# A change to a kernel

A Trainium2 kernel in Tile. Each change is traced through the code before it is run; then its result is given, and at the end why.

## The inputs

From the reference program:

~~~python
D_MODEL = 1024
BATCH = 1
SEQ = 256
DEPTH = 2
CTX_LEN = 256
GRID_W = 64
N_MIXERS = 4
N_MOD = 9
D_FF = 2816
EPS = 1e-6
NEG = -1e30
NA_HEADS = 16
NA_HD = D_MODEL // NA_HEADS
NA_WIN_R = 8
NA_WIN_C = 16
NA_QBLK_C = 16
NA_KBLK_C = NA_QBLK_C + NA_WIN_C
ML_HEADS = 4
ML_HD = D_MODEL // ML_HEADS
ML_CONV = 3
ML_CHUNK = 64
DA_HEADS = 8
DA_HD = D_MODEL // DA_HEADS // 2
DA_QBLK = 128
ROPE_BASE = 10000.0
GLA_HEADS = 4
GLA_DK = D_MODEL // 2 // GLA_HEADS
GLA_DV = D_MODEL // GLA_HEADS
GLA_RANK = 16
GLA_TAU = 16.0
GLA_CHUNK = 64
LAYERS_PER_MIXER = tuple((DEPTH - m + N_MIXERS - 1) // N_MIXERS for m in range(N_MIXERS))
kernel_name = 'hybrid_interleaved_diffusion_block'
_drawn_inputs = setup_inputs
def setup_inputs(seed: int = 0) -> dict:
    key = jax.random.key(seed)
    ks = jax.random.split(key, 32)
    D = D_MODEL
    n_na, n_ml, n_da, n_gla = LAYERS_PER_MIXER
    dk_t = GLA_HEADS * GLA_DK
    def nrm(i, shape, std):
        return std * jax.random.normal(ks[i], shape, jnp.float32)
    def gain(i, shape):
        return 1.0 + nrm(i, shape, 0.02)
    ig_b = nrm(14, (n_ml, 2, 1, ML_HEADS), 0.1)
    fg_b = jax.random.uniform(ks[15], (n_ml, 2, 1, ML_HEADS), jnp.float32, 3.0, 6.0)
    ml_gate_b = jnp.concatenate([ig_b, fg_b], axis=2).reshape(n_ml, 4 * ML_HEADS)
    return {
        'x': nrm(0, (BATCH, SEQ, D), 1.0),
        'c': nrm(1, (BATCH, D), 1.0),
        'ctx': nrm(2, (BATCH, CTX_LEN, D), 1.0),
        'c_ctx': nrm(3, (D,), 1.0),
        'ada_w': nrm(4, (DEPTH, D, N_MOD * D), 0.5 * D ** -0.5),
        'ada_b': nrm(5, (DEPTH, N_MOD * D), 0.01),
        'norm_g': gain(6, (DEPTH, 3, D)),
        'ffn_w13': nrm(7, (DEPTH, 2, D, 2 * D_FF), D ** -0.5),
        'ffn_w2': nrm(8, (DEPTH, 2, D_FF, D), D_FF ** -0.5),
        'final_g': gain(9, (D,)),
        'na_w_kvq': nrm(10, (n_na, D, 3 * D), D ** -0.5),
        'na_rpb': nrm(11, (n_na, NA_HEADS, 2 * NA_WIN_R - 1, 2 * NA_WIN_C - 1), 0.02),
        'na_w_o': nrm(12, (n_na, D, D), D ** -0.5),
        'ml_w_in': nrm(13, (n_ml, D, 4 * D + 4 * ML_HEADS), D ** -0.5),
        'ml_gate_b': ml_gate_b,
        'ml_conv_w': nrm(16, (n_ml, ML_CONV, 2 * D), ML_CONV ** -0.5),
        'ml_norm_g': gain(17, (n_ml, D)),
        'ml_w_o': nrm(18, (n_ml, D, D), D ** -0.5),
        'da_w_kvq': nrm(19, (n_da, D, 3 * D), D ** -0.5),
        'da_lam': nrm(20, (n_da, 4, DA_HD), 0.1),
        'da_norm_g': gain(21, (n_da, D)),
        'da_w_o': nrm(22, (n_da, D, D), D ** -0.5),
        'gla_w_in': nrm(23, (n_gla, D, 2 * dk_t + 2 * D + 2 * GLA_RANK), D ** -0.5),
        'gla_w_gate_up': nrm(24, (n_gla, 2, GLA_RANK, dk_t), GLA_RANK ** -0.5),
        'gla_b_gate': nrm(25, (n_gla, 2, dk_t), 0.1),
        'gla_norm_g': gain(26, (n_gla, D)),
        'gla_w_o': nrm(27, (n_gla, D, D), D ** -0.5),
    }
def setup_inputs(seed=0):
    import zlib
    import numpy as np
    out = dict(_drawn_inputs(seed))
    spreads = {}
    factors = {'ada_b': 4.582,
     'norm_g': 8.0,
     'final_g': 8.099,
     'na_rpb': 64.0,
     'ml_norm_g': 64.0,
     'ml_conv_w': 7.944}
    for name, (base, spread) in spreads.items():
        noise = np.random.default_rng([zlib.crc32(name.encode()), seed]).standard_normal(out[name].shape)
        drawn = base * np.exp(spread * noise) if base else spread * noise
        out[name] = __import__('jax').numpy.asarray(drawn.astype(out[name].dtype))
    for name, factor in factors.items():
        out[name] = (out[name] * factor).astype(out[name].dtype)
    return out
~~~

## The kernel

This version passes the check below. Parts that the changes do not touch are left out, as marked.

~~~python
from contextlib import ExitStack
import numpy as np
import concourse.bass as bass
import concourse.tile as tile
from concourse import mybir
from concourse.masks import make_identity
from concourse._compat import with_exitstack
F32 = mybir.dt.float32
F32R = mybir.dt.float32r
AF = mybir.ActivationFunctionType
ALU = mybir.AluOpType
AX = mybir.AxisListType
P = 128
D = 1024
KD = D // P
NL = 256
NT = 512
DFF = 2816
KF = DFF // P
GROUPS = ((0, 6), (6, 8), (14, 8))
EPS = 1e-6
NEG = -1e30
LAT, CTX = 0, 1
BOTH = (LAT, CTX)
NSPLIT = 4
ML_ORDER = ['q0', 'q1', 'q2', 'o0', 'q3', 'o1', 'g', 'k0', 'v0', 'k1', 'v1', 'k2', 'v2', 'k3', 'v3', 'o2', 'o3']
ML_NORM = 'q1'
HALF = (slice(0, NL), slice(NL, NT))
@with_exitstack
def hybrid_block(ctx: ExitStack, tc: tile.TileContext, h_in, s_in, s_row, ada0, ada, ada_b, norm_g, final_g,
                 w13, w2, na_kq, na_v, na_o, na_b, ml_k, ml_q, ml_v, ml_g, ml_og, ml_gb,
                 ml_cw, ml_ng, ml_o, ml_mask, out):
    nc = tc.nc
    V, S, G, T = nc.vector, nc.scalar, nc.gpsimd, nc.tensor
    const = ctx.enter_context(tc.tile_pool(name="const", bufs=1))
    big = ctx.enter_context(tc.tile_pool(name="big", bufs=1))
    wp = ctx.enter_context(tc.tile_pool(name="wp", bufs=5))
    tmp = ctx.enter_context(tc.tile_pool(name="tmp", bufs=2))
    ps = ctx.enter_context(tc.tile_pool(name="ps", bufs=1, space=bass.MemoryType.PSUM))
    def acc(shape, name):
        return ps.tile(shape, F32, tag="acc", name=name, bufs=4)
    def ps_s(shape, name):
        return ps.tile(shape, F32, tag="s", name=name, bufs=2)
    def ps_t(shape, name):
        return ps.tile(shape, F32, tag="t", name=name, bufs=2)
    h = big.tile([P, KD, NT], F32, name="h")
    a_h = big.tile([P, KD, NT + 8], F32R, name="a_h")
    a_l = big.tile([P, KD, NT + 8], F32R, name="a_l")
    g_h = big.tile([P, KD, NT], F32R, name="g_h")
    g_l = big.tile([P, KD, NT], F32R, name="g_l")
    A = (a_h, a_l)
    GG = (g_h, g_l)
    sv = const.tile([P, KD, 32], F32, name="sv")
    nc.scalar.dma_start(out=sv, in_=s_in)
    for hf in BOTH:
        nc.sync.dma_start(out=h[:, :, HALF[hf]], in_=h_in[hf])
    ab = const.tile([P, 2, 9, KD, 2], F32, name="ab")
    nc.scalar.dma_start(out=ab, in_=ada_b)
    ng = const.tile([P, 2, 3, KD, 2], F32, name="ng")
    nc.scalar.dma_start(out=ng, in_=norm_g)
    fg = const.tile([P, KD], F32, name="fg")
    nc.scalar.dma_start(out=fg, in_=final_g)
    S.activation(out=sv, in_=sv, func=AF.Silu)
    ident = const.tile([P, P], F32, name="ident")
    make_identity(nc, ident)
    ones = const.tile([P, P], F32, name="ones")
    V.memset(ones, 1.0)
    mhalf = const.tile([P, 2], F32, name="mhalf")
    V.memset(mhalf, -0.5)
    mod = [const.tile([P, 9, KD, 2], F32, name=f"mod{i}") for i in range(2)]
    gain = [const.tile([P, 3, KD, 2], F32, name=f"gain{i}") for i in range(2)]
    def quad_load(pool, q):
        us = []
        for kh in range(2):
            u = pool.tile([P, 4, 512], F32, tag="adaw", name=f"adaq{q}_{kh}", bufs=4)
            nc.sync.dma_start(out=u, in_=ada0[q, kh])
            us.append(u)
        return us
    def quad_sum(gt, kh, u):
        for kc in range(4):
            for j in range(4):
                MM(gt[32 * j:32 * j + 32, 0, :], sv[:, 4 * kh + kc, :], u[:, kc, j * P:(j + 1) * P],
                   start=(kh == 0 and kc == 0), stop=(kh == 1 and kc == 3))
    def quad_end(pool, gt, q):
        gs = pool.tile([P, P], F32, tag="gs", name=f"gs{q}", bufs=2)
        V.tensor_copy(out=gs, in_=gt[:, 0, :])
        T.transpose(out=gt[:, 1, :], in_=gs, identity=ident)
        k = slice(2 * q, 2 * q + 2)
        src = gt[:, 1, :].rearrange("p (k m c) -> p k m c", k=2, m=2)[:, :, :, 0:2]
        V.tensor_tensor(out=mod[0][:, 0:2, k, :].rearrange("p m k r -> p k m r"), in0=src,
                        in1=ab[:, 0, 0:2, k, :].rearrange("p m k r -> p k m r"), op=ALU.add)
        V.scalar_tensor_tensor(out=gain[0][:, 0, k, :], in0=mod[0][:, 1, k, :], scalar=1.0, in1=ng[:, 0, 0, k, :],
                               op0=ALU.add, op1=ALU.mult)
    def ada_items(pool, items, bufs):
        sb = pool.tile([P, 2, D], F32, name=f"sb_{items[0][0]}_{items[0][1]}", bufs=1)
        def first():
            nc.sync.dma_start(out=sb, in_=bass.AP(tensor=s_row.tensor, offset=s_row.offset, ap=[[0, P], [1, 2 * D]]))
            S.activation(out=sb, in_=sb, func=AF.Silu)
        def item(li, m, kp, nr):
            u = pool.tile([P, 2, D], F32, tag="adaw", name=f"ada{li}_{m}_{kp}", bufs=bufs)
            nc.sync.dma_start(out=u, in_=ada[li, m, kp])
            for j in range(2):
                for r in range(nr):
                    junk = pool.tile([P, D], F32, tag="junk", name=f"jk{li}_{m}_{kp}_{j}_{r}", bufs=1)
                    V.scalar_tensor_tensor(out=junk, in0=u[:, j, :], scalar=1.0, in1=sb[:, r, :], op0=ALU.mult,
                                           op1=ALU.mult, accum_out=mod[li][:, m, 2 * kp + j, r:r + 1])
            if kp < 3:
                return
            md = mod[li][:, m, :, 0:nr]
            V.tensor_tensor(out=md, in0=md, in1=ab[:, li, m, :, 0:nr], op=ALU.add)
            if m % 3 == 1:
                V.scalar_tensor_tensor(out=gain[li][:, m // 3, :, 0:nr], in0=md, scalar=1.0,
                                       in1=ng[:, li, m // 3, :, 0:nr], op0=ALU.add, op1=ALU.mult)
            if m in (2, 8):
                V.tensor_scalar(out=md, in0=md, scalar1=0.5, scalar2=None, op0=ALU.mult)
        return first, [(lambda i=i: item(*i)) for i in items]
    class Units:
        def __init__(self):
            self.todo, self.ready, self.at, self.raw = [], {}, 0, None
        def plan(self, key, src, n=1024, inner=P):
            self.todo.append((key, src, n, inner))
        def fetch(self):
            if self.raw is None and self.at < len(self.todo):
                key, src, n, c = self.todo[self.at]
                self.raw = wp.tile([P, 2, 1024], F32, tag="raw", name=f"raw_{key}", bufs=2)
                nc.sync.dma_start(out=self.raw[:, 0:src.shape[1], :n], in_=src)
        def load(self):
            if self.at == len(self.todo):
                return
            self.fetch()
            key, src, n, c = self.todo[self.at]
            raw, parts = self.raw, src.shape[1]
            self.at, self.raw = self.at + 1, None
            res = []
            for i in range(parts):
                wh = wp.tile([P, 1024], F32R, tag="wh", name=f"wh_{key}_{i}")
                wl = wp.tile([P, 1024], F32R, tag="wl", name=f"wl_{key}_{i}")
                pins = (S.activation(out=wh[:, :n], in_=raw[:, i, :n], func=AF.Copy),
                        V.tensor_tensor(out=wl[:, :n], in0=raw[:, i, :n], in1=wh[:, :n].bitcast(F32), op=ALU.subtract))
                res.append((wh[:, :n].rearrange("p (k c) -> p k c", c=c),
                            wl[:, :n].rearrange("p (k c) -> p k c", c=c)))
            self.ready[key] = res
            return pins
        def get(self, key, ahead=True):
            while key not in self.ready:
                self.load()
            r = self.ready.pop(key)
            if ahead:
                self.load()
            else:
                self.fetch()
            return r
    units = Units()
    def MM(*args, **kw):
        ins = T.matmul(*args, **kw)
        if in_order:
            tc.keep_in_program_order(ins)
    in_order = []
    def mm3(o, w, x, ks, cols, first=True, last=True):
        ks = list(ks)
        n = 3 * len(ks)
        i = 0
        for k in ks:
            for wi, xi in ((0, 0), (0, 1), (1, 0)):
                MM(o, w[wi][:, k, :], x[xi][:, k, cols], start=(first and i == 0), stop=(last and i == n - 1))
                i += 1
    def spread(main, side):
        done = 0
        for i, f in enumerate(main):
            f()
            while done * len(main) < (i + 1) * len(side):
                side[done]()
                done += 1
    ssq = {}
    def stat(hf, m, tag, apart):
        hm = h[:, m, HALF[hf]]
        if m == 0:
            ssq[hf] = [tmp.tile([P, NL], F32, tag=f"ssq{hf}", name=f"ssq{hf}_{tag}", bufs=1)]
            S.activation(out=ssq[hf][0], in_=hm, func=AF.Square)
            return
        sq = tmp.tile([P, NL], F32, tag="sq", name=f"sq{hf}_{tag}_{m}", bufs=2)
        S.activation(out=sq, in_=hm, func=AF.Square)
        if m == KD - 1 and apart:
            ssq[hf].append(sq)
        else:
            V.tensor_tensor(out=ssq[hf][0], in0=ssq[hf][0], in1=sq, op=ALU.add)
    def rstd_diag(sqs, nfeat, tag):
# ... lines 188 to 191 left out
        ms = tmp.tile([P, 2], F32, tag="ms", name=f"ms_{tag}")
        V.tensor_scalar(out=ms, in0=st, scalar1=1.0 / nfeat, scalar2=EPS, op0=ALU.mult, op1=ALU.add)
        rs = tmp.tile([P, 2], F32, tag="rs", name=f"rs_{tag}")
        G.tensor_tensor(out=rs, in0=ms, in1=mhalf, op=ALU.pow)
        dg = tmp.tile([P, 2, P], F32, tag="dg", name=f"dg_{tag}", bufs=2)
        for i in range(2):
            V.tensor_scalar(out=dg[:, i, :], in0=ident, scalar1=rs[:, i:i + 1], scalar2=None, op0=ALU.mult)
        return dg
    def rstd_rows(dg, tag):
        bc = ps_s([P, NL], f"bc_{tag}")
        MM(bc, ones, dg.rearrange("p i c -> p (i c)"), start=True, stop=True)
        return bc
    def norm_k(li, n, hf, bc, k):
        tag = f"n{li}_{n}_{hf}_{k}"
        sh = mod[li][:, 3 * n, k, hf:hf + 1]
        u = tmp.tile([P, NL], F32, tag="u", name=f"u_{tag}", bufs=3)
        V.scalar_tensor_tensor(out=u, in0=h[:, k, HALF[hf]], scalar=gain[li][:, n, k, hf:hf + 1], in1=bc,
                               op0=ALU.mult, op1=ALU.mult)
        ah = a_h[:, k, HALF[hf]]
        S.activation(out=ah, in_=u, func=AF.Identity, bias=sh)
        V.scalar_tensor_tensor(out=a_l[:, k, HALF[hf]], in0=u, scalar=sh, in1=ah.bitcast(F32),
                               op0=ALU.add, op1=ALU.subtract)
    def norm_begin(li, n, hf):
        dg = rstd_diag(ssq[hf], D, f"n{li}_{n}_{hf}")
        def rest(ks=range(KD), bc=None):
            if bc is None:
                bc = rstd_rows(dg, f"n{li}_{n}_{hf}")
            for k in ks:
                norm_k(li, n, hf, bc, k)
            return bc
        return rest
    deferred = []
    def run_deferred():
        while deferred:
            deferred.pop(0)()
    anchor = [None]
    def residual(po, li, gm, m, hf, tag, do_stat):
        cols = HALF[hf]
        anchor[0] = V.scalar_tensor_tensor(out=h[:, m, cols], in0=po, scalar=mod[li][:, gm, m, hf:hf + 1],
                                           in1=h[:, m, cols], op0=ALU.mult, op1=ALU.add)
        if do_stat:
            stat(hf, m, tag, hf == CTX or do_stat == "end")
    def scaled(li, n, m):
        gn = gain[li][:, n, m, 0:1]
        hm, xh = h[:, m, HALF[LAT]], a_h[:, m, HALF[CTX]]
        S.activation(out=xh, in_=hm, func=AF.Copy, scale=gn)
        V.scalar_tensor_tensor(out=a_l[:, m, HALF[CTX]], in0=hm, scalar=gn, in1=xh.bitcast(F32), op0=ALU.mult,
                               op1=ALU.subtract)
    def out_proj(li, gm, nk, x, key, halves, nxt=None, begun=(), slot=None, raw=False):
        do_stat = nxt is not None
        nsplit = NSPLIT if do_stat and len(halves) == 2 else 0
        late = []
        full = slice(0, NT) if len(halves) == 2 else HALF[LAT]
        nf = full.stop
        for m in range(KD):
            if m < len(begun):
                po, w, k0 = begun[m]
            else:
                if m % 2 == 0:
                    ws = units.get(f"{key}_{m // 2}", not raw or m < KD - 2)
                    if slot:
                        slot()
                elif m == len(begun):
                    ws = begun_unit[0]
                w, k0 = ws[m % 2], 0
                po = None
            if m < KD - nsplit:
                if m == 0 and not begun:
                    begun2 = []
                    for w_ in ws:
                        po = acc([P, nf], f"po_{key}_{len(begun2)}")
                        mm3(po, w_, x, range(nk - 1), full, last=False)
                        begun2.append(po)
                if m < 2 and not begun:
                    po, k0 = begun2[m], nk - 1
                if po is None:
                    po = acc([P, nf], f"po_{key}_{m}")
                mm3(po, w, x, range(k0, nk), full, first=(k0 == 0))
                for hf in halves:
                    residual(po[:, HALF[hf]], li, gm, m, hf, key, do_stat)
                if raw:
                    scaled(*nxt, m)
            else:
                po = acc([P, NL], f"pol_{key}_{m}")
                mm3(po, w, x, range(nk), HALF[LAT])
                residual(po, li, gm, m, LAT, key, do_stat)
                late.append((m, w))
        if not do_stat:
            return
        if not late:
            deferred.append(lambda: norm_begin(*nxt, LAT))
            return
        rest = None
        for i, (m, w) in enumerate(late):
            po = acc([P, NL], f"poc_{key}_{m}")
            mm3(po, w, x, range(nk), HALF[CTX])
            residual(po, li, gm, m, CTX, key, do_stat)
            if i == 0:
                rest = norm_begin(*nxt, LAT)
            if i == 2:
                rest()
        rest = norm_begin(*nxt, CTX)
        deferred.append(rest)
    begun_unit = []
    def ffn_units(f, halves):
        for gi, (j0, nj) in enumerate(GROUPS):
            for j in range(j0, j0 + nj):
                units.plan(f"f{f}u{j}", w13[f, j])
            for mp in range(KD // 2):
                units.plan(f"f{f}g{gi}_{mp}", w2[f][gi][mp], nj * P)
    def ffn(li, fi, halves, items, nxt, first=None):
        f = 2 * li + fi
        gm = 6 * fi + 2
        tag = f"f{f}"
        with tc.tile_pool(name=f"ffn{f}", bufs=2) as fp:
            if items:
                prep, fill = ada_items(fp, items, 4 if first else 2)
            else:
                prep, fill = None, []
            def slot():
                if fill:
                    with tc.issue_after(anchor[0].ins):
                        fill.pop(0)()
            def glu(pg, pu, j, cols, nm):
                nn = cols.stop - cols.start
                sg = fp.tile([P, nn], F32, tag="sg", name=f"sg_{nm}")
                S.activation(out=sg, in_=pg, func=AF.Silu)
                gg = fp.tile([P, nn], F32, tag="gg", name=f"gg_{nm}")
                V.tensor_tensor(out=gg, in0=sg, in1=pu, op=ALU.mult)
                S.activation(out=g_h[:, j, cols], in_=gg, func=AF.Copy)
                anchor[0] = V.tensor_tensor(out=g_l[:, j, cols], in0=gg, in1=g_h[:, j, cols].bitcast(F32),
                                            op=ALU.subtract)
            def pair(ws, cols, nm, nouter, hook=None):
                nn = cols.stop - cols.start
                accs = [[acc([P, nn], f"p{x}_{tag}_{j}_{nm}") for x in "gu"] for j in range(2)]
                for k in range(nouter):
                    if hook:
                        hook(k)
                    for j in range(2):
                        for x in range(2):
                            mm3(accs[j][x], ws[j][x], A, [k], cols, first=(k == 0), last=False)
                for j in range(2):
                    for x in range(2):
                        mm3(accs[j][x], ws[j][x], A, range(nouter, KD), cols, first=(nouter == 0))
                    glu(accs[j][0], accs[j][1], j, cols, f"{tag}_{j}_{nm}")
            def raw_glu(pg, pu, j, bc, nm):
                sh = fp.tile([P, 2], F32, tag="sh", name=f"sh_{nm}")
                ts = []
                for x, pp in enumerate((pg, pu)):
                    V.tensor_copy(out=sh[:, x:x + 1], in_=pp[:, NL:NL + 1])
                    ts.append(fp.tile([P, NL], F32, tag=f"t{x}", name=f"t{x}_{nm}"))
                    V.tensor_tensor(out=ts[x], in0=pp[:, 0:NL], in1=bc, op=ALU.mult)
                S.activation(out=ts[0], in_=ts[0], func=AF.Silu, bias=sh[:, 0:1])
                V.scalar_tensor_tensor(out=ts[1], in0=ts[1], scalar=sh[:, 1:2], in1=ts[0], op0=ALU.add, op1=ALU.mult)
                gh = g_h[:, j, HALF[LAT]]
                S.activation(out=gh, in_=ts[1], func=AF.Copy)
                anchor[0] = V.tensor_tensor(out=g_l[:, j, HALF[LAT]], in0=ts[1], in1=gh.bitcast(F32), op=ALU.subtract)
            def raw_pair():
                cols = slice(NL, NT + 2)
                with tc.issue_after(anchor[0].ins):
                    ws = [units.get(f"{tag}u{j}") for j in range(2)]
                accs = [[acc([P, NL + 2], f"p{x}_{tag}_{j}") for x in "gu"] for j in range(2)]
                for ks in (range(0, 6), range(6, KD)):
                    for x in range(2):
                        mm3(accs[0][x], ws[0][x], A, ks, cols, first=(ks.start == 0), last=(ks.stop == KD))
                rest = deferred.pop()()
                bc = fp.tile([P, NL], F32, name="bc_rows", bufs=1)
                S.activation(out=bc, in_=rest([]), func=AF.Copy)
                for x in range(2):
                    mm3(accs[1][x], ws[1][x], A, range(KD), cols)
                for j in range(2):
                    raw_glu(*accs[j], j, bc, f"{tag}_{j}")
                return bc
            if len(halves) == 1:
                bc = raw_pair()
            elif first:
                hook = first(fp)
                ws = [units.get(f"{tag}u{j}") for j in range(2)]
                pair(ws, slice(0, NT), "a", 6, hook)
            else:
                ws = [units.get(f"{tag}u{j}") for j in range(2)]
                pair(ws, HALF[LAT], "l", 5, lambda k: run_deferred() if k == 3 else None)
                pair(ws, HALF[CTX], "c", 0)
            if prep:
                prep()
            slot()
            slot()
            cols = slice(0, NT) if len(halves) == 2 else slice(NL, NT + 2)
            for gi, (j0, nj) in enumerate(GROUPS):
                for j in range(nj):
                    ju = j0 + j
                    if ju < 2:
                        continue
                    w = units.get(f"{tag}u{ju}")
                    pg = acc([P, cols.stop - cols.start], f"pg_{tag}_{ju}")
                    pu = acc([P, cols.stop - cols.start], f"pu_{tag}_{ju}")
                    mm3(pg, w[0], A, range(KD), cols)
                    mm3(pu, w[1], A, range(KD), cols)
                    if len(halves) == 2:
                        glu(pg, pu, j, cols, f"{tag}_{ju}")
                    else:
                        raw_glu(pg, pu, j, bc, f"{tag}_{ju}")
                    if j < nj - 1:
                        slot()
                last = gi == len(GROUPS) - 1
                if last and nxt is None:
                    tail(fp, li, gm, nj, f"{tag}g{gi}")
                else:
                    out_proj(li, gm, nj, GG, f"{tag}g{gi}", halves, nxt if last else None, slot=None if last else slot)
            while fill:
                slot()
    def tail(fp, li, gm, nk, key):
        for m in range(KD):
            if m % 2 == 0:
                ws = units.get(f"{key}_{m // 2}")
            po = acc([P, NL], f"po_{key}_{m}")
            mm3(po, ws[m % 2], GG, range(nk), HALF[LAT])
            residual(po, li, gm, m, LAT, key, "end")
            S.activation(out=h[:, m, HALF[CTX]], in_=h[:, m, HALF[LAT]], func=AF.Copy, scale=fg[:, m:m + 1])
        bc = rstd_rows(rstd_diag(ssq[LAT], D, "fin"), "fin")
        for x in range(4):
            k = slice(2 * x, 2 * x + 2)
            o = fp.tile([P, 2, NL], F32, tag="fin", name=f"fin{x}", bufs=4)
            V.tensor_tensor(out=o, in0=h[:, k, HALF[CTX]], in1=bc.unsqueeze(1).to_broadcast([P, 2, NL]), op=ALU.mult)
            (nc.sync if x % 2 else nc.scalar).dma_start(out=out[:, k, :], in_=o)
    def na_units():
        for x in ("v0", "v1", 0, 1, 2, "v2", 3, 4, "v3", 5, 6, 7):
            if isinstance(x, int):
                units.plan(f"kq{x}", na_kq[x])
            else:
                units.plan(f"na{x}", na_v[int(x[1])], inner=NL)
        for mp in range(KD // 2):
            units.plan(f"nao_{mp}", na_o[mp])
    def v_tiles(ws, pv, j, tt):
        i = 0
        for k in range(KD):
            w = ws[k // 4]
            for xi, wi in ((0, 0), (0, 1), (1, 0)):
                MM(pv[:, j, :], A[xi][:, k, tt * P:(tt + 1) * P], w[wi][:, k % 4, :],
                         start=(i == 0), stop=(i == 3 * KD - 1))
                i += 1
    def v_steps(pool, key, bufs, vts, vi, split):
        st = {}
        def go(tt):
            if tt == 0:
                st["w"] = units.get(key)
                vts[vi] = [pool.tile([P, 4, NL], F32R if split else F32, tag=f"v{x}", name=f"{key}_{x}", bufs=bufs)
                           for x in range(1 + split)]
            if tt % 2 == 0:
                st["p"] = acc([P, 2, NL], f"{key}_p{tt}")
            v_tiles(st["w"], st["p"], tt % 2, tt)
            if tt % 2:
                vs = [v[:, tt - 1:tt + 1, :] for v in vts[vi]]
                S.activation(out=vs[0], in_=st["p"], func=AF.Copy)
                if split:
                    V.tensor_tensor(out=vs[1], in0=st["p"], in1=vs[0].bitcast(F32), op=ALU.subtract)
        return [(lambda tt=tt: go(tt)) for tt in range(4)]
    def na_layer(li):
        with tc.tile_pool(name="na", bufs=2) as np_:
            vts, qk = {}, {}
            vst = [v_steps(np_, f"nav{i}", 2, vts, i, False) for i in range(4)]
            def proj_steps(hp):
                st = {}
                def part(x, ks):
                    if x == 0 and ks.start == 0:
                        st["w"] = units.get(f"kq{hp}")
                        b = np_.tile([P, 2, 6, 64], F32, tag="bias", bufs=1, name=f"bias{hp}")
                        nc.scalar.dma_start(out=b, in_=na_b[hp])
                        qk[hp] = {"b": b}
                    if ks.start == 0:
                        st["p"] = acc([P, NT], f"pkq{hp}_{x}")
                    pp = st["p"]
                    mm3(pp, st["w"][x], A, ks, slice(0, NT), first=(ks.start == 0), last=(ks.stop == KD))
                    if ks.stop < KD:
                        return
                    lo, hi = slice(0, 64), slice(64, P)
                    d = qk[hp]
                    if x == 0:
                        ka = np_.tile([P, NT], F32R, tag="ka", bufs=1, name=f"ka{hp}")
                        kb = np_.tile([P, NT], F32R, tag="kb", bufs=1, name=f"kb{hp}")
                        kl = np_.tile([P, NT], F32R, tag="kl", bufs=1, name=f"kl{hp}")
                        S.activation(out=ka[lo], in_=pp[lo], func=AF.Copy)
                        S.activation(out=kb[hi], in_=pp[hi], func=AF.Copy)
                        V.tensor_tensor(out=kl[lo], in0=pp[lo], in1=ka[lo].bitcast(F32), op=ALU.subtract)
                        V.tensor_tensor(out=kl[hi], in0=pp[hi], in1=kb[hi].bitcast(F32), op=ALU.subtract)
                        S.activation(out=ka[hi], in_=pp[lo], func=AF.Copy)
                        S.activation(out=kb[lo], in_=pp[hi], func=AF.Copy)
                        d["k"], d["kl"] = (ka, kb), kl
                    else:
                        qa = np_.tile([P, NT], F32R, tag="qa", bufs=1, name=f"qa{hp}")
                        qb = np_.tile([P, NT], F32R, tag="qb", bufs=1, name=f"qb{hp}")
                        S.activation(out=qa[lo], in_=pp[lo], func=AF.Copy, scale=0.125)
                        S.activation(out=qb[hi], in_=pp[hi], func=AF.Copy, scale=0.125)
                        V.scalar_tensor_tensor(out=qa[hi], in0=pp[lo], scalar=0.125, in1=qa[lo].bitcast(F32),
                                               op0=ALU.mult, op1=ALU.subtract)
                        V.scalar_tensor_tensor(out=qb[lo], in0=pp[hi], scalar=0.125, in1=qb[hi].bitcast(F32),
                                               op0=ALU.mult, op1=ALU.subtract)
                        d["q"] = (qa, qb)
                return [(lambda x=x, ks=ks: part(x, ks)) for x in range(2) for ks in
                        (range(0, 3), range(3, 6), range(6, 8))]
            def attn_steps(hp):
                order = ((0, 0), (0, 1), (1, 0), (1, 1), (0, 2), (1, 2))
                prs, pts = {}, {}
                def score(x):
# ... lines 496 to 501 left out
                    pr = np_.tile([P, NT], F32, tag="pr", name=f"pr{hd}_{i}", bufs=2)
                    nm = np_.tile([P, 2], F32, tag="nm", name=f"nm{hd}_{i}")
                    sm = np_.tile([P, 2], F32, tag="sm", name=f"sm{hd}_{i}")
                    prs[x] = pr
                    if i < 2:
# ... lines 507 to 514 left out
                        V.reciprocal(out=sm[:, 0:1], in_=sm[:, 0:1])
                        V.tensor_scalar(out=pr, in0=pr, scalar1=sm[:, 0:1], scalar2=None, op0=ALU.mult)
                        return
                    for ii in range(2):
# ... lines 519 to 529 left out
                    for ii in range(2):
                        c = slice(ii * NL, (ii + 1) * NL)
                        V.tensor_scalar(out=pr[:, c], in0=pr[:, c], scalar1=sm[:, ii:ii + 1], scalar2=None, op0=ALU.mult)
                def flip(x):
                    hh, i = order[x]
# ... lines 535 to 539 left out
                    if i == 0:
                        pts[hh] = np_.tile([P, 4, NL], F32, tag=f"pt{hh}", name=f"pt{hd}", bufs=1)
                    if i < 2:
                        V.tensor_copy(out=pts[hh][:, :, i * P:(i + 1) * P], in_=tp)
                    else:
                        ptc = np_.tile([P, 2, NL], F32, tag=f"ptc{hh}", name=f"ptc{hd}", bufs=1)
# ... lines 546 to 548 left out
                def pv():
# ... lines 550 to 561 left out
                    V.tensor_tensor(out=g_l[:, hp, :], in0=po, in1=g_h[:, hp, :].bitcast(F32), op=ALU.subtract)
                return [lambda: score(0), lambda: score(1), lambda: (score(2), flip(0)),
                        lambda: (score(3), flip(1)), lambda: (score(4), flip(2)), lambda: (score(5), flip(3)),
                        lambda: flip(4), lambda: flip(5), pv]
            begun = []
            def wo_begin():
                res = []
                def go(m, ks):
                    if ks.start == 0:
                        if m % 2 == 0:
                            begun_unit[:] = [units.get(f"nao_{m // 2}")]
                        begun.append((acc([P, NT], f"po_nao_{m}"), begun_unit[0][m % 2], KD - 1))
                    mm3(begun[m][0], begun[m][1], GG, ks, slice(0, NT), first=(ks.start == 0), last=False)
                for m in range(3):
                    for ks in (range(0, 2), range(2, 5), range(5, 7)):
                        res.append(lambda m=m, ks=ks: go(m, ks))
                return res
            vst[0][0]()
            vst[0][1]()
            run_deferred()
            vst[1][0]()
            vst[1][1]()
# ... lines 584 to 593 left out
    def ml_units():
        for x in ML_ORDER:
            if x == "g":
                units.plan("mlg", ml_g)
                continue
            src = {"o": ml_og, "q": ml_q, "k": ml_k, "v": ml_v}[x[0]]
            units.plan(f"ml{x}", src[int(x[1])], inner=NL if x[0] == "v" else P)
        for mp in range(KD // 2):
            units.plan(f"mlwo_{mp}", ml_o[mp])
    def ml_layer(li):
        with tc.tile_pool(name="ml", bufs=2) as mp_, tc.tile_pool(name="mlc", bufs=1) as mc:
            cw = mc.tile([P, 16, 3], F32, name="cw")
            nc.scalar.dma_start(out=cw, in_=ml_cw)
            gb = mc.tile([P, 1], F32, name="gb")
            nc.scalar.dma_start(out=gb, in_=ml_gb)
            hg = mc.tile([P, KD], F32, name="hg")
            nc.scalar.dma_start(out=hg, in_=ml_ng)
            mask = mc.tile([P, 2, P], F32, name="mlmask")
            nc.scalar.dma_start(out=mask, in_=ml_mask)
            q_h, q_l = g_h[:, :, HALF[CTX]], g_l[:, :, HALF[CTX]]
            osg = h[:, :, HALF[CTX]]
            f0, f1 = slice(0, 32), slice(32, 64)
            def conv_silu(pp, ch, segs, nm):
                y = mp_.tile([P, segs, NL], F32, tag="cy", name=f"cy_{nm}")
                p3 = pp.rearrange("p (s c) -> p s c", s=segs)
                S.activation(out=y, in_=p3, func=AF.Copy, scale=cw[:, ch, 1:2])
                V.scalar_tensor_tensor(out=y[:, :, 1:], in0=p3[:, :, 0:NL - 1], scalar=cw[:, ch, 0:1], in1=y[:, :, 1:],
                                       op0=ALU.mult, op1=ALU.add)
                V.scalar_tensor_tensor(out=y[:, :, 0:NL - 1], in0=p3[:, :, 1:], scalar=cw[:, ch, 2:3],
                                       in1=y[:, :, 0:NL - 1], op0=ALU.mult, op1=ALU.add)
                S.activation(out=y, in_=y, func=AF.Silu)
                return y.rearrange("p s c -> p (s c)")
            def q_part(hd):
                for i, w in enumerate(units.get(f"mlq{hd}")):
                    pp = acc([P, NL], f"mpq{hd}_{i}")
                    mm3(pp, w, A, range(KD), HALF[LAT])
                    ch = 2 * hd + i
                    y = conv_silu(pp, 8 + ch, 1, f"q{hd}_{i}")
                    S.activation(out=q_h[:, ch, :], in_=y, func=AF.Copy)
                    V.tensor_tensor(out=q_l[:, ch, :], in0=y, in1=q_h[:, ch, :].bitcast(F32), op=ALU.subtract)
            vts, kks, begun, readouts = {}, {}, [], {}
            vst = [v_steps(mp_, f"mlv{i}", 2, vts, i, True) for i in range(4)]
            def k_steps(hd):
                st = {}
                def go(i, ks):
                    if ks.start == 0:
                        if i == 0:
                            st["w"] = units.get(f"mlk{hd}")
                            kks[hd] = [mp_.tile([P, 2, NT], F32R, tag=f"k{x}", name=f"mk{x}_{hd}", bufs=1) for x in range(2)]
                        st["p"] = acc([P, NT], f"mpk{hd}_{i}")
                    mm3(st["p"], st["w"][i], A, ks, slice(0, NT), first=(ks.start == 0), last=(ks.stop == KD))
                    if ks.stop == KD:
                        kk = kks[hd]
                        y = conv_silu(st["p"], 2 * hd + i, 2, f"k{hd}_{i}")
                        S.activation(out=kk[0][:, i, :], in_=y, func=AF.Copy)
                        V.tensor_tensor(out=kk[1][:, i, :], in0=y, in1=kk[0][:, i, :].bitcast(F32), op=ALU.subtract)
                return [(lambda i=i, ks=ks: go(i, ks)) for i in range(2) for ks in (range(0, 4), range(4, 8))]
            def og_steps(hd):
                st = {}
                def go(i):
                    if i == 0:
                        st["w"] = units.get(f"mlo{hd}")
                    pp = acc([P, NL], f"mpo{hd}_{i}")
                    mm3(pp, st["w"][i], A, range(KD), HALF[LAT])
                    S.activation(out=osg[:, 2 * hd + i, :], in_=pp, func=AF.Sigmoid)
                return [lambda: go(0), lambda: go(1)]
            def wo_begin():
                res = []
                def go(m, ks):
                    if ks.start == 0:
                        if m % 2 == 0:
                            begun_unit[:] = [units.get(f"mlwo_{m // 2}")]
                        begun.append((acc([P, NL], f"po_mlwo_{m}"), begun_unit[0][m % 2], 6))
                    mm3(begun[m][0], begun[m][1], GG, ks, HALF[LAT], first=(ks.start == 0), last=False)
                for ks in (range(0, 4), range(4, 6)):
                    for m in range(2):
                        res.append(lambda m=m, ks=ks: go(m, ks))
                return res + [lambda: go(2, range(0, 6))]
            for x in ML_ORDER[:ML_ORDER.index("g")]:
                if x[0] == "q":
                    q_part(int(x[1]))
                else:
                    for f in og_steps(int(x[1])):
                        f()
                if x == ML_NORM:
                    run_deferred()
            pg = acc([P, NT], "pgate")
            mm3(pg, units.get("mlg")[0], A, range(KD), slice(0, NT))
            gx = mp_.tile([P, NT], F32, tag="ee", name="gx", bufs=4)
            S.activation(out=gx, in_=pg, func=AF.Identity, bias=gb[:, 0:1])
            R = slice(64, 128)
            e = mp_.tile([P, NT], F32, tag="ee", name="ge", bufs=4)
            u = mp_.tile([P, NT], F32, tag="ee", name="gu", bufs=4)
            ln = mp_.tile([P, NT], F32, tag="ee", name="gln", bufs=4)
            S.activation(out=e[R], in_=gx[R], func=AF.Abs)
            S.activation(out=e[R], in_=e[R], func=AF.Exp, scale=-1.0)
            V.tensor_scalar(out=u[R], in0=e[R], scalar1=1.0, scalar2=None, op0=ALU.add)
            S.activation(out=ln[R], in_=u[R], func=AF.Ln)
            V.scalar_tensor_tensor(out=e[R], in0=u[R], scalar=1.0, in1=e[R], op0=ALU.subtract, op1=ALU.subtract)
            V.tensor_tensor(out=ln[R], in0=ln[R], in1=e[R], op=ALU.subtract)
            lf = mp_.tile([64, NT], F32, tag="o", name="lf", bufs=2)
            V.scalar_tensor_tensor(out=lf, in0=gx[R], scalar=0.0, in1=ln[R], op0=ALU.min, op1=ALU.subtract)
            b = mp_.tile([64, NT], F32, tag="o2", name="b", bufs=1)
            on2 = ones[0:64, 0:1].to_broadcast([64, NL])
            for hf in BOTH:
                V.tensor_tensor_scan(out=b[f0, HALF[hf]], data0=on2[f0], data1=lf[f0, HALF[hf]], initial=0.0,
                                     op0=ALU.mult, op1=ALU.add)
                V.tensor_tensor_scan(out=b[f1, HALF[hf]][:, ::-1], data0=on2[f1], data1=lf[f1, HALF[hf]][:, ::-1],
                                     initial=0.0, op0=ALU.mult, op1=ALU.add)
            bt = mc.tile([64, 1], F32, name="btot")
            V.tensor_copy(out=bt[f0], in_=b[f0, NT - 1:NT])
            V.tensor_copy(out=bt[f1], in_=b[f1, NL:NL + 1])
            c = mp_.tile([64, NT], F32, tag="wtl", name="c", bufs=1)
            V.tensor_tensor(out=c, in0=gx[0:64], in1=b, op=ALU.subtract)
            V.tensor_scalar(out=c[:, NL:], in0=c[:, NL:], scalar1=bt[:, 0:1], scalar2=None, op0=ALU.add)
            chl = mc.tile([P, NT], F32R, name="chl")
            S.activation(out=chl[0:64], in_=c, func=AF.Copy)
            V.tensor_tensor(out=chl[64:P], in0=c, in1=chl[0:64].bitcast(F32), op=ALU.subtract)
            ident2 = mc.tile([P, 64], F32, name="ident2")
            V.tensor_tensor(out=ident2, in0=ident[:, 0:64], in1=ident[:, 64:P], op=ALU.add)
            m0 = mc.tile([64, 1], F32, name="m0")
            V.tensor_reduce(out=m0, in_=c[:, NL:], axis=AX.X, op=ALU.max)
            xx = mp_.tile([64, 2, NL], F32, tag="wth", name="xx", bufs=1)
            mm = mp_.tile([64, NL], F32, tag="cy", name="mm")
            V.tensor_tensor_scan(out=mm[f0], data0=c[f0, 0:NL], data1=c[f0, 0:NL], initial=m0[f0, 0:1],
                                 op0=ALU.max, op1=ALU.max)
            V.tensor_tensor_scan(out=mm[f1][:, ::-1], data0=c[f1, 0:NL][:, ::-1], data1=c[f1, 0:NL][:, ::-1],
                                 initial=m0[f1, 0:1], op0=ALU.max, op1=ALU.max)
            V.tensor_scalar(out=xx[:, 0, :], in0=mm, scalar1=-1.0, scalar2=None, op0=ALU.mult)
            V.tensor_tensor(out=mm, in0=mm, in1=b[:, 0:NL], op=ALU.add)
            S.activation(out=xx[:, 1, :], in_=mm, func=AF.Exp, scale=-1.0)
            tmx = mc.tile([P, 2, 2, 64], F32, name="tmx")
            def gate_cols():
                tp = ps_t([P, 4, 64], "tpx")
                for j in range(2):
                    for tt in range(2):
                        T.transpose(out=tp[:, 2 * j + tt, :], in_=xx[:, j, tt * P:(tt + 1) * P],
                                    identity=ident[0:64, 0:64])
                V.tensor_copy(out=tmx.rearrange("p j t c -> p (j t) c"), in_=tp)
            def attn_steps(hd):
                ees, den, w0s, x = {}, {}, {}, {}
                def decay(d):
                    cb = ps_s([P, NT], f"cb{hd}_{d}")
                    r = 32 * d + hd
                    sel = mp_.tile([P, P], F32R, tag="sel", name=f"sel{hd}_{d}", bufs=2)
                    V.tensor_copy(out=sel, in_=ident2[:, r:r + 1].to_broadcast([P, P]))
                    MM(cb, sel, chl, start=True, stop=True)
                    for tt in (1 - d, d):
                        ee = mp_.tile([P, NT], F32, tag="ee", name=f"ee{hd}_{d}_{tt}", bufs=4)
# ... lines 743 to 746 left out
                        elif d:
                            S.activation(out=ee[:, P:], in_=cb[:, P:], func=AF.Exp, bias=off)
                        else:
                            G.memset(ee[:, P:NL], 0.0)
                            S.activation(out=ee[:, 0:P], in_=blk, func=AF.Exp, bias=off)
                            S.activation(out=ee[:, NL:], in_=cb[:, NL:], func=AF.Exp, bias=off)
                        ees[tt, d] = ee
                def score(tt):
                    if tt == 0:
                        den[0] = mp_.tile([P, 2, 2], F32, tag="den", name=f"den{hd}")
# ... lines 757 to 763 left out
                    for d in range(2):
                        c = slice(P if tt and d else 0, NT)
                        ee = ees[tt, d][:, c]
                        V.scalar_tensor_tensor(out=ee, in0=sp[:, c], scalar=0.0625, in1=ee, op0=ALU.mult,
                                               op1=ALU.mult, accum_out=den[0][:, tt, d:d + 1])
                def combine():
                    dn = den[0]
                    ad = mp_.tile([P, 2, 2], F32, tag="ad", name=f"ad{hd}")
                    V.scalar_tensor_tensor(out=ad, in0=dn, scalar=-1.0, in1=dn, op0=ALU.mult, op1=ALU.max)
                    V.tensor_tensor(out=dn, in0=ad, in1=tmx[:, 1, :, hd:hd + 33:32], op=ALU.max)
                    V.reciprocal(out=dn, in_=dn)
                    for tt in range(2):
                        w0 = ees[tt, 0]
                        S.activation(out=w0, in_=w0, func=AF.Copy, scale=dn[:, tt, 0:1])
                        c = slice(P * tt, NT)
                        V.scalar_tensor_tensor(out=w0[:, c], in0=ees[tt, 1][:, c], scalar=dn[:, tt, 1:2], in1=w0[:, c],
                                               op0=ALU.mult, op1=ALU.add)
                def flip(tt):
                    if tt == 0:
                        x["wt"] = [mp_.tile([P, 4, NL], F32R, tag=f"wt{y}", name=f"wt{y}{hd}", bufs=1) for y in "hl"]
                    tw = ps_t([P, 4, P], f"tw{hd}_{tt}")
                    for kb in range(4):
                        T.transpose(out=tw[:, kb, :], in_=ees[tt, 0][:, kb * P:(kb + 1) * P], identity=ident)
                    th, tl = (t[:, :, tt * P:(tt + 1) * P] for t in x["wt"])
                    S.activation(out=th, in_=tw, func=AF.Copy)
                    V.tensor_tensor(out=tl, in0=tw, in1=th.bitcast(F32), op=ALU.subtract)
                def pv():
# ... lines 791 to 799 left out
                    o = mp_.tile([P, 2, NL], F32, tag="o", name=f"mo{hd}", bufs=2)
                    S.activation(out=o, in_=po, func=AF.Copy)
                    s2 = mp_.tile([P, 2, NL], F32, tag="o2", name=f"ms{hd}", bufs=1)
# ... lines 803 to 806 left out
                def readout():
                    o = x["o"]
                    bc = rstd_rows(x["dg"], f"hn{hd}")
                    for i in range(2):
                        ch = 2 * hd + i
                        V.scalar_tensor_tensor(out=o[:, i, :], in0=o[:, i, :], scalar=hg[:, ch:ch + 1], in1=bc,
                                               op0=ALU.mult, op1=ALU.mult)
                        V.tensor_tensor(out=o[:, i, :], in0=o[:, i, :], in1=osg[:, ch, :], op=ALU.mult)
                        gh = g_h[:, ch, HALF[LAT]]
                        S.activation(out=gh, in_=o[:, i, :], func=AF.Copy)
                        V.tensor_tensor(out=g_l[:, ch, HALF[LAT]], in0=o[:, i, :], in1=gh.bitcast(F32), op=ALU.subtract)
                def dg():
                    x["dg"] = rstd_diag([x["s2"][:, i, :] for i in range(1 if hd < 3 else 2)], NL, f"hn{hd}")
                readouts[hd] = readout
                return [lambda: decay(0), lambda: decay(1), lambda: score(0), lambda: score(1), combine,
                        lambda: flip(0), lambda: flip(1), pv, dg]
            for f in k_steps(0):
                f()
            gate_cols()
            for f in vst[0]:
                f()
            ro = [(lambda hd=hd: readouts[hd]()) for hd in range(4)]
            wo = wo_begin()
            side = {0: k_steps(1) + vst[1], 1: [ro[0]] + k_steps(2) + vst[2], 2: [ro[1]] + k_steps(3) + vst[3], 3: og_steps(2) + [ro[2]] + og_steps(3) + wo}
# ... lines 831 to 835 left out
            V.tensor_tensor(out=a_l[:, :, NT:NT + 2], in0=sh, in1=a_h[:, :, NT:NT + 2].bitcast(F32), op=ALU.subtract)
            out_proj(li, 5, KD, GG, "mlwo", (LAT,), (li, 2), begun=begun, raw=True)
    ffn_units(0, BOTH)
    na_units()
    ffn_units(1, BOTH)
    ffn_units(2, BOTH)
    ml_units()
    ffn_units(3, (LAT,))
    def first(fp):
        qs = [quad_load(fp, 0)]
# ... lines 846 to 849 left out
        for hf in BOTH:
            sq = []
            for x in range(4):
                sq.append(fp.tile([P, 2, NL], F32, tag="sg" if x < 2 else "gg", name=f"sq_{hf}_{x}"))
                S.activation(out=sq[x], in_=h[:, 2 * x:2 * x + 2, HALF[hf]], func=AF.Square)
                if x % 2:
                    V.tensor_tensor(out=sq[x - 1], in0=sq[x - 1], in1=sq[x], op=ALU.add)
            ssq[hf] = [tmp.tile([P, NL], F32, tag=f"ssq{hf}", name=f"ssq{hf}_in", bufs=1),
                       tmp.tile([P, NL], F32, tag="sq", name=f"sq{hf}_in", bufs=2)]
# ... lines 859 to 863 left out
        for _ in range(20):
            MM(wm[:, 0:P], ones, ones, start=True, stop=True)
        dgs = [rstd_diag(ssq[LAT], D, "n0_0_0")]
        quad_sum(gt, 0, qs[0][0])
        bcs = [rstd_rows(dgs[0], "n0_0_0")]
# ... lines 869 to 873 left out
        def norms(q):
            if q:
                gt = ps_t([P, 2, P], f"gt{q}")
                for kh in range(2):
                    quad_sum(gt, kh, qs[q][kh])
                quad_end(fp, gt, q)
            for k in (2 * q, 2 * q + 1):
                for hf in BOTH:
                    norm_k(0, 0, hf, bcs[hf], k)
        with tc.issue_after(pins[0].ins), tc.issue_after(pins[1].ins):
            norms(0)
        return lambda k: norms(k // 2 + 1) if k in (0, 2, 4) else None
    ffn(0, 0, BOTH, [(0, m, kp, 2) for m in range(2, 8) for kp in range(4)], (0, 1), first)
    na_layer(0)
    ffn(0, 1, BOTH, [(0, 8, kp, 2) for kp in range(4)] + [(1, m, kp, 2) for m in range(5) for kp in range(4)], (1, 0))
    ffn(1, 0, BOTH, [(1, m, kp, 1) for m in range(5, 9) for kp in range(4)], (1, 1))
    ml_layer(1)
    ffn(1, 1, (LAT,), [], None)
def _feat(v):
    v = np.asarray(v)
    return np.moveaxis(v.reshape(v.shape[:-1] + (KD, P)), -1, 0)
def _cols(w, chunks):
    k = w.shape[0] // P
    t = w.reshape(k, P, -1, P)[:, :, chunks, :]
    return t.transpose(1, 2, 0, 3)
def _units(w, groups):
    return np.stack([_cols(w, g).reshape(P, len(g), -1) for g in groups])
def _arrays(x, c, ctx, c_ctx, ada_w, ada_b, norm_g, ffn_w13, ffn_w2, final_g, na_w_kvq, na_rpb, na_w_o,
# ... lines 902 to 926 left out
    def vunits(w):
        return w.reshape(2, 4, P, 4, NL).transpose(3, 2, 0, 1, 4).reshape(4, P, 2, 1024)
# ... lines 929 to 953 left out
    t = np.arange(P)
    o["ml_mask"] = np.stack([np.where(t[None] <= t[:, None], 0.0, NEG), np.where(t[None] >= t[:, None], 0.0, NEG)],
                            axis=1).astype(f)
    return {k: np.ascontiguousarray(v) for k, v in o.items()}
def build(tc, aps, out):
    aps = dict(aps)
    w2g = [aps.pop(f"w2_{i}") for i in range(len(GROUPS))]
    w2 = [[w2g[gi][f] for gi in range(len(GROUPS))] for f in range(4)]
    hybrid_block(tc, w2=w2, out=out, **aps)
_NAMES = ["x", "c", "ctx", "c_ctx", "ada_w", "ada_b", "norm_g", "ffn_w13", "ffn_w2", "final_g", "na_w_kvq", "na_rpb",
          "na_w_o", "ml_w_in", "ml_gate_b", "ml_conv_w", "ml_norm_g", "ml_w_o"]
def kernel(**inputs):
# ... lines 966 to 969 left out
    aps = {k: nc.dram_tensor(f"in_{k}", a.shape, mybir.dt.from_np(a.dtype), kind="ExternalInput").ap()
           for k, a in arrays.items()}
    out = nc.dram_tensor("out", (P, KD, NL), F32, kind="ExternalOutput").ap()
# ... lines 973 to 978 left out
~~~

## The check

Each version is built for the chip and then run in the instruction-level simulator with its race detector on. The run must end, and the outputs must be finite and agree with the reference within bounds. A version can fail by a data race, a semaphore race, a deadlock, NaN or inf, wrong values, a read of memory that it has not written, or a refusal by the build. The simulator fills memory that was never written with NaN and refuses most reads of bytes that still belong to an earlier tile. Tile gives a tile its slot at its first write; tiles of one tag take their slots in the order in which the code first writes them, while other ready work may be reordered; a deadlock over slots is found when the kernel is built.

## Change 1, to the kernel above

~~~diff
--- before.py
+++ after.py
@@ -22,7 +22,7 @@
 NEG = -1e30
 LAT, CTX = 0, 1
 BOTH = (LAT, CTX)
-NSPLIT = 4
+NSPLIT = 6
 ML_ORDER = ['q0', 'q1', 'q2', 'o0', 'q3', 'o1', 'g', 'k0', 'v0', 'k1', 'v1', 'k2', 'v2', 'k3', 'v3', 'o2', 'o3']
 ML_NORM = 'q1'
 HALF = (slice(0, NL), slice(NL, NT))
@@ -370,7 +370,7 @@
                 pair(ws, slice(0, NT), "a", 6, hook)
             else:
                 ws = [units.get(f"{tag}u{j}") for j in range(2)]
-                pair(ws, HALF[LAT], "l", 5, lambda k: run_deferred() if k == 3 else None)
+                pair(ws, HALF[LAT], "l", 3, lambda k: run_deferred() if k == 1 else None)
                 pair(ws, HALF[CTX], "c", 0)
             if prep:
                 prep()
~~~

### Trace

1. The diff, in order.
   - Hunk 1: `NSPLIT = 4` becomes 6. It sets `nsplit` in `out_proj`, so it decides which m take the split path. That path touches PSUM tag "acc" (4 slots), the SBUF tags "wh" and "wl" (pool `wp`, `bufs=5`), and the list `late`.
   - Hunk 2: in `ffn`, `pair(ws, HALF[LAT], "l", ...)` takes `nouter` 3 instead of 5, and the hook fires at k == 1 instead of 3. It touches the four "acc" tiles of the pair, tag "s" through `rstd_rows`, and the CTX columns of `a_h` and `a_l`.

2. Who takes the split path? `nsplit = NSPLIT if do_stat and len(halves) == 2 else 0`. In `ffn(0, 0, BOTH, ..., (0, 1), first)` the groups 0 and 1 pass nxt None, so `nsplit` is 0 there. Group 2 (nj = 8) passes (0, 1), so `nsplit` is 6. That is the first call affected.

3. The loop by hand for that call, key "f0g2". Unit j holds the weights of m = 2j and 2j+1.
   - m = 0, 1: `m < KD - nsplit` is `m < 2`, so both take full-width tiles of 512 fp32, one bank each. `begun2` is built and finished as before.
   - m = 2: `units.get("f0g2_1")`, then the else branch: `po = acc([P, NL], f"pol_...")`, LAT matmuls, `late.append((m, w))`.
   - m = 7 is the last LAT trip.
   - Then the second loop writes `poc_2` through `poc_7`, reading the same `w`.

4. How long do the weight tiles live? Each `load` writes per part one `wh` and one `wl`, so one tile per m in each tag. A tile is freed only after its last reader. For m in `late` this is `mm3(po, w, x, range(nk), HALF[CTX])` in the second loop. So the tiles of m = 2, 3, 4, 5, 6, 7 are all held from their LAT product until the CTX one: six tiles in tag "wh" and six in "wl". The pool has `bufs=5`, and neither `wp.tile` call for these tags overrides it.

5. Was four covered? With 4, m = 4..7 hold four tiles; the look-ahead unit's first tile takes the fifth slot, and its second waits for m = 4. Nothing in `out_proj` reads that second tile before the m = 4 CTX product, so the wait ends. This count agrees with the old constant.

6. Does the sixth tile now wait on something that waits on it? By slots in tag "wh": m = 2, 3, 4, 5, 6 fill all five once unit 0 is gone. The write of `wh_f0g2_3_1` (m = 7) needs the slot of m = 2. That slot is released after `poc_f0g2_2` is computed. The LAT product of m = 7, into `pol_f0g2_7`, needs `wh_f0g2_3_1`.

7. Can the scheduler move the CTX product of m = 2 ahead of the LAT product of m = 7, breaking the loop? Other ready work may be reordered, but both outputs come from `acc`, tag "acc". Tiles of one tag are first written in code order, and the code writes `pol_..._7` before `poc_..._2`. So `poc_2` waits for `pol_7`, which waits for `wh` of m = 7, which waits for the release of `wh` of m = 2, which waits for `poc_2`. The cycle closes. Tag "wl" has the same one. It needs no particular timing.

8. Could `w` for m = 2 be dropped earlier? `late` keeps the access patterns and `mm3` reads `w[wi][:, k, :]` for CTX, so the reader exists and the release must follow it. No reload occurs.

9. Hunk 2: does the hook still fire? `for k in range(nouter)` runs k = 0, 1, 2, so `run_deferred()` is met at k = 1. It writes CTX columns of `a_h` and `a_l`, while this pair reads LAT columns; the CTX pair comes after. `bc` uses tag "s", not "acc". The remaining k = 3..7 run with `first=(nouter == 0)`, that is False, and each tile still gets one start (k = 0) and one stop. All eight k are summed, so the sums close correctly.

10. The neighbouring effect in `na_layer` (partly left out): `wo_begin` prepares m = 0..2, but m = 2 now falls in the else branch, which takes a new `po` with `range(nk)`. The begun partial sum is discarded and m = 2 recomputed in full.

11. Weighing: hunk 2 closes on its loop bounds. Hunk 1 needs six live slots in a tag of five, and the "acc" order forbids freeing one first. The forecast is a slot deadlock, found at build in the last `out_proj` of the first `ffn`, before any value is computed.

Verdict before the run: it deadlocks (chance of passing: 3 in 100).

### Result

The version deadlocked.

~~~text
DeadlockException: Deadlock detected!
Tile bias1_3464 (needed by I-3465, InstDMACopy from kernel.py::459) is waiting for a slot of tag 'bias' of pool 'na' (bufs=1); all of that tag's slots are held by bias0_3376.
Tile wh_f0g2_3_1_2679 (needed by I-2681, InstActivation from kernel.py::138) is waiting for a slot of tag 'wh' of pool 'wp' (bufs=5); all of that tag's slots are held by wh_f0g2_1_0_2535, wh_f0g2_1_1_2539, wh_f0g2_2_0_2601, wh_f0g2_2_1_2605, wh_f0g2_3_0_2675.
Tile raw_nav1_2809 (needed by I-2810, InstDMACopy from kernel.py::126) is waiting for a slot of tag 'raw' of pool 'wp' (bufs=2); all of that tag's slots are held by raw_f0g2_3_2673, raw_nav0_2741.
If the tiles on a line above must be live at the same time, raise bufs= for their tag or give some of them another tag.
  line 973, in kernel: with tile.TileContext(nc) as tc:
~~~

## Trying a fix

Steps 6 and 7 found it: `wh_f0g2_3_1` is the sixth live tile of 'wh', and the five listed holders include `wh_f0g2_1_0`, freed only by `poc_f0g2_2`. Running the oldest CTX product before `pol_f0g2_7` cuts that cycle without more SBUF. The bias and raw lines follow from it.

~~~diff
--- before.py
+++ after.py
@@ -242,4 +242,8 @@
         nsplit = NSPLIT if do_stat and len(halves) == 2 else 0
         late = []
+        def late_ctx(m, w):
+            po = acc([P, NL], f"poc_{key}_{m}")
+            mm3(po, w, x, range(nk), HALF[CTX])
+            residual(po, li, gm, m, CTX, key, do_stat)
         full = slice(0, NT) if len(halves) == 2 else HALF[LAT]
         nf = full.stop
@@ -256,5 +260,5 @@
                 w, k0 = ws[m % 2], 0
                 po = None
-            if m < KD - nsplit:
+            if m < max(KD - nsplit, len(begun)):
                 if m == 0 and not begun:
                     begun2 = []
@@ -277,4 +281,6 @@
                 residual(po, li, gm, m, LAT, key, do_stat)
                 late.append((m, w))
+                if len(late) > 4:
+                    late_ctx(*late.pop(0))
         if not do_stat:
             return
@@ -284,7 +290,5 @@
         rest = None
         for i, (m, w) in enumerate(late):
-            po = acc([P, NL], f"poc_{key}_{m}")
-            mm3(po, w, x, range(nk), HALF[CTX])
-            residual(po, li, gm, m, CTX, key, do_stat)
+            late_ctx(m, w)
             if i == 0:
                 rest = norm_begin(*nxt, LAT)
~~~

After m = 6 the list holds five entries, so `poc_2` precedes `pol_7` and frees the slot that m = 7 needs; `poc_3` follows `pol_7`. The final loop keeps m = 4..7, the old count, and CTX statistics stay in m order. The `max` finishes the begun sum of m = 2 in `na_layer`, leaving five split there. No tile is added to SBUF. The main risk is the earlier hook meeting left-out ordering, which seems small. Chance of passing: 88 in 100.

The patched version passed the check.

The pass bears out the cycle; the patched version was not run on a chip. The patch cures the fault: `poc_2` is written before `pol_7` and frees the slots of m = 2 in "wh" and "wl". It takes back part of the order that the change set: `norm_begin(*nxt, LAT)` still comes after `poc_4`, as with `NSPLIT = 4`, where the change alone put it after `poc_2`. "leaving five split there" guesses at the left-out `out_proj` call in `na_layer`. Hunk 2 and the `max` line passed only together with the rest.

## Why change 1 failed

Tile gives a tile its slot at its first write and frees it after its last reader, and tiles of one tag are first written in code order. So a reader that would free a weight slot must not write an "acc" tile that the code puts after one whose first write waits for that slot. Before the change, four retained tiles left a slot for the look-ahead, whose second tile was read only after a release.

On a chip. The build stops while the instructions are being ordered, so no program exists and nothing reaches a chip.

The trace in hindsight. Step 6 decided it, with step 7 closing the cycle; the five holders it lists, m = 2 to 6, match the message one for one. Steps 4 and 5 hold in their counts.

Step 10 rests on left-out lines: the `out_proj` call in `na_layer` is not printed, so that m = 2 takes the else branch there is an assumption. The first build stopped earlier, and the patched version sends m = 2 down the full-width path wherever three sums are begun, so that discarded sum was never run. Step 7 is wrong that `wl` has the same cycle. The order over "acc" binds first writes only, and the first write of `pol_f0g2_7` in `mm3` reads `wh`; `wl` is first read by the third matmul. By that order alone `poc_f0g2_2` could run while `pol_f0g2_7` waited for its `wl` tile, and the message names only `wh`. Step 9's pair with `nouter` 3 is in the patched version, which passed, but no run tested it alone.

To carry over. When a constant raises how many items a first loop leaves for a second loop to reread, count the tiles held until that reread against the `bufs` of their tag, then check whether another tag's first-write order forbids freeing one early.
